# Conformer convolution: one more depthwise tap per tile on TensorE, and a later reciprocal-RMS step on ScalarE and VectorE in the first conv tile

A Trainium2 kernel in raw Bass, reviewed for correctness before it was run.

## The reference

~~~python
import math
import jax, jax.numpy as jnp
from jax import lax
import numpy as np
D_MODEL = 1024
BATCH = 1
SEQ = 512
DEPTH = 1
CHUNK = 64
Q_BLOCK = 128
SB_HEADS = 8
SB_HEAD_DIM = 64
DA_HEADS = 4
DA_HEAD_DIM = 64
SB_WIDTH = SB_HEADS * SB_HEAD_DIM
DA_WIDTH = DA_HEADS * 2 * DA_HEAD_DIM
IN_WIDTH = 3 * SB_WIDTH + 3 * DA_WIDTH
N_BRANCH = 2
ROPE_THETA = 500000.0
ROPE_DIM = DA_HEAD_DIM // 4
D_FF = ((8 * D_MODEL // 3 + 255) // 256) * 256
EPS = 1e-6
NEG_INF = -1e30
def _rmsnorm(x, g):
    xf = x.astype(jnp.float32)
    y = xf * lax.rsqrt(jnp.mean(xf * xf, axis=-1, keepdims=True) + EPS) * g.astype(jnp.float32)
    return y.astype(x.dtype)
def _heads(t, n_heads):
    b, s, _ = t.shape
    return t.reshape(b, s, n_heads, -1).transpose(0, 2, 1, 3)
def _merge_heads(t):
    b, h, s, d = t.shape
    return t.transpose(0, 2, 1, 3).reshape(b, s, h * d)
def _to_blocks(t):
    b, h, s, d = t.shape
    return t.reshape(b, h, s // Q_BLOCK, Q_BLOCK, d).transpose(2, 0, 1, 3, 4)
def _from_blocks(t):
    nb, b, h, qb, d = t.shape
    return t.transpose(1, 2, 0, 3, 4).reshape(b, h, nb * qb, d)
def _partial_rope(t):
    s = t.shape[2]
    pos = jnp.arange(s, dtype=jnp.float32)
    inv_freq = ROPE_THETA ** (-jnp.arange(0, ROPE_DIM, 2, dtype=jnp.float32) / ROPE_DIM)
    ang = pos[:, None] * inv_freq[None, :]
    cos, sin = jnp.cos(ang), jnp.sin(ang)
    tf = t.astype(jnp.float32)
    half = ROPE_DIM // 2
    x1, x2, rest = tf[..., :half], tf[..., half:ROPE_DIM], tf[..., ROPE_DIM:]
    rot = jnp.concatenate([x1 * cos - x2 * sin, x2 * cos + x1 * sin, rest], axis=-1)
    return rot.astype(t.dtype)
def _stick_breaking_attention(q, k, v):
    s_len = q.shape[2]
    nb = s_len // Q_BLOCK
    scale = q.shape[-1] ** -0.5
    kf = k.astype(jnp.float32)
    vf = v.astype(jnp.float32)
    kpos = jnp.arange(s_len)
    def one_block(args):
        qb, t0 = args
        tpos = t0 + jnp.arange(Q_BLOCK)
        mask = kpos[None, :] < tpos[:, None]
        z = jnp.einsum('bhqd,bhkd->bhqk', qb.astype(jnp.float32), kf) * scale
        log_1mb = jnp.where(mask, jax.nn.log_sigmoid(-z), 0.0)
        between = lax.cumsum(log_1mb, axis=3, reverse=True) - log_1mb
        a = jnp.where(mask, jnp.exp(jax.nn.log_sigmoid(z) + between), 0.0)
        return jnp.einsum('bhqk,bhkd->bhqd', a, vf)
    out = lax.map(one_block, (_to_blocks(q), jnp.arange(nb) * Q_BLOCK))
    return _from_blocks(out).astype(v.dtype)
def _diff_attention(q1, q2, k1, k2, v, lam):
    s_len = q1.shape[2]
    nb = s_len // Q_BLOCK
    scale = q1.shape[-1] ** -0.5
    k1f, k2f, vf = k1.astype(jnp.float32), k2.astype(jnp.float32), v.astype(jnp.float32)
    kchunk = jnp.arange(s_len) // CHUNK
    lamf = lam.astype(jnp.float32)
    def one_block(args):
        q1b, q2b, t0 = args
        tchunk = (t0 + jnp.arange(Q_BLOCK)) // CHUNK
        mask = kchunk[None, :] <= tchunk[:, None]
        s1 = jnp.einsum('bhqd,bhkd->bhqk', q1b.astype(jnp.float32), k1f) * scale
        s2 = jnp.einsum('bhqd,bhkd->bhqk', q2b.astype(jnp.float32), k2f) * scale
        p1 = jax.nn.softmax(jnp.where(mask, s1, NEG_INF), axis=-1)
        p2 = jax.nn.softmax(jnp.where(mask, s2, NEG_INF), axis=-1)
        return jnp.einsum('bhqk,bhkd->bhqd', p1 - lamf * p2, vf)
    out = lax.map(one_block, (_to_blocks(q1), _to_blocks(q2), jnp.arange(nb) * Q_BLOCK))
    return _from_blocks(out).astype(v.dtype)
def first_inputs(seed: int = 0) -> dict:
    key = jax.random.key(seed)
    ks = jax.random.split(key, 20)
    L = DEPTH
    def w(k, shape, fan_in):
        return jax.random.normal(k, shape, jnp.float32) * fan_in ** -0.5
    def gain(k, shape):
        return 1.0 + 0.02 * jax.random.normal(k, shape, jnp.float32)
    return {
        "x": jax.random.normal(ks[0], (BATCH, SEQ, D_MODEL), jnp.float32),
        "g_mix": gain(ks[1], (L, D_MODEL)),
        "w_in": w(ks[2], (L, D_MODEL, IN_WIDTH), D_MODEL),
        "g_q": gain(ks[3], (L, DA_HEAD_DIM)),
        "g_k": gain(ks[4], (L, DA_HEAD_DIM)),
        "lam_q1": 0.1 * jax.random.normal(ks[5], (L, DA_HEAD_DIM), jnp.float32),
        "lam_k1": 0.1 * jax.random.normal(ks[6], (L, DA_HEAD_DIM), jnp.float32),
        "lam_q2": 0.1 * jax.random.normal(ks[7], (L, DA_HEAD_DIM), jnp.float32),
        "lam_k2": 0.1 * jax.random.normal(ks[8], (L, DA_HEAD_DIM), jnp.float32),
        "g_sub": gain(ks[9], (L, 2 * DA_HEAD_DIM)),
        "w_branch_a": w(ks[10], (L, SB_WIDTH, D_MODEL), SB_WIDTH),
        "w_branch_b": w(ks[11], (L, DA_WIDTH, D_MODEL), DA_WIDTH),
        "w_gate": w(ks[12], (L, D_MODEL, N_BRANCH * D_MODEL), D_MODEL),
        "b_gate": 0.02 * jax.random.normal(ks[13], (L, N_BRANCH * D_MODEL), jnp.float32),
        "w_out": w(ks[14], (L, D_MODEL, D_MODEL), D_MODEL),
        "g_ffn": gain(ks[15], (L, D_MODEL)),
        "w_ffn_gate": w(ks[16], (L, D_MODEL, D_FF), D_MODEL),
        "w_ffn_up": w(ks[17], (L, D_MODEL, D_FF), D_MODEL),
        "w_ffn_down": w(ks[18], (L, D_FF, D_MODEL), D_FF),
    }
def first_block(x, g_mix, w_in, g_q, g_k, lam_q1, lam_k1, lam_q2, lam_k2, g_sub,
              w_branch_a, w_branch_b, w_gate, b_gate, w_out, g_ffn,
              w_ffn_gate, w_ffn_up, w_ffn_down):
    b, s, _ = x.shape
    for layer in range(DEPTH):
        lambda_init = 0.8 - 0.6 * math.exp(-0.3 * layer)
        h = _rmsnorm(x, g_mix[layer])
        proj = jnp.einsum('bsd,de->bse', h, w_in[layer])
        sb_q, sb_k, sb_v, da_q, da_k, da_v = jnp.split(
            proj, np.cumsum([SB_WIDTH, SB_WIDTH, SB_WIDTH, DA_WIDTH, DA_WIDTH]).tolist(), axis=-1)
        o_a = _stick_breaking_attention(_heads(sb_q, SB_HEADS), _heads(sb_k, SB_HEADS),
                                        _heads(sb_v, SB_HEADS))
        o_a = _merge_heads(o_a)
        qh = _heads(da_q, DA_HEADS)
        kh = _heads(da_k, DA_HEADS)
        vh = _heads(da_v, DA_HEADS)
        q1 = _partial_rope(_rmsnorm(qh[..., :DA_HEAD_DIM], g_q[layer]))
        q2 = _partial_rope(_rmsnorm(qh[..., DA_HEAD_DIM:], g_q[layer]))
        k1 = _partial_rope(_rmsnorm(kh[..., :DA_HEAD_DIM], g_k[layer]))
        k2 = _partial_rope(_rmsnorm(kh[..., DA_HEAD_DIM:], g_k[layer]))
        lam = (jnp.exp(jnp.sum(lam_q1[layer].astype(jnp.float32) * lam_k1[layer].astype(jnp.float32)))
               - jnp.exp(jnp.sum(lam_q2[layer].astype(jnp.float32) * lam_k2[layer].astype(jnp.float32)))
               + lambda_init)
        o_b = _diff_attention(q1, q2, k1, k2, vh, lam)
        o_b = _rmsnorm(o_b, g_sub[layer]) * (1.0 - lambda_init)
        o_b = _merge_heads(o_b.astype(x.dtype))
        gates = jax.nn.sigmoid(jnp.einsum('bsd,de->bse', h, w_gate[layer]) + b_gate[layer])
        gates = gates.reshape(b, s, N_BRANCH, D_MODEL)
        br_a = jnp.einsum('bsc,cd->bsd', o_a, w_branch_a[layer])
        br_b = jnp.einsum('bsc,cd->bsd', o_b, w_branch_b[layer])
        merged = gates[:, :, 0] * br_a + gates[:, :, 1] * br_b
        x = x + jnp.einsum('bsd,de->bse', merged, w_out[layer])
        h2 = _rmsnorm(x, g_ffn[layer])
        ff = jax.nn.silu(jnp.einsum('bsd,df->bsf', h2, w_ffn_gate[layer])) * \
            jnp.einsum('bsd,df->bsf', h2, w_ffn_up[layer])
        x = x + jnp.einsum('bsf,fd->bsd', ff, w_ffn_down[layer])
    return x
DEPTH_2 = 2
N_A_LAYERS = DEPTH_2 // 2
N_B_LAYERS = DEPTH_2 - N_A_LAYERS
CONV_WIDTH = 31
FOX_HEADS = 16
FOX_HEAD_DIM = D_MODEL // FOX_HEADS
MEM_LEN = 256
MEM_HEADS = 4
MEM_HEAD_DIM = D_MODEL // MEM_HEADS
D_FF_2 = 4 * D_MODEL
RMS_EPS = 1e-6
LN_EPS = 1e-5
def rmsnorm(x, g):
    xf = x.astype(jnp.float32)
    y = xf * lax.rsqrt(jnp.mean(xf * xf, axis=-1, keepdims=True) + RMS_EPS)
    return (y * g.astype(jnp.float32)).astype(x.dtype)
def layernorm(x, g, b):
    xf = x.astype(jnp.float32)
    mu = jnp.mean(xf, axis=-1, keepdims=True)
    var = jnp.mean(jnp.square(xf - mu), axis=-1, keepdims=True)
    y = (xf - mu) * lax.rsqrt(var + LN_EPS)
    return (y * g.astype(jnp.float32) + b.astype(jnp.float32)).astype(x.dtype)
def conformer_conv(h, w_pw1, b_pw1, w_dw, b_dw, ln_g, ln_b, w_pw2, b_pw2):
    u = h @ w_pw1 + b_pw1
    a, gate = jnp.split(u, 2, axis=-1)
    u = a * jax.nn.sigmoid(gate)
    u = lax.conv_general_dilated(
        u, w_dw[:, None, :].astype(u.dtype),
        window_strides=(1,), padding=[(CONV_WIDTH - 1, 0)],
        dimension_numbers=("NWC", "WIO", "NWC"),
        feature_group_count=D_MODEL) + b_dw
    u = jax.nn.silu(layernorm(u, ln_g, ln_b))
    return u @ w_pw2 + b_pw2
def fox_attention(h, w_q, w_o, k, v, c_bhs):
    B, S, _ = h.shape
    nb = S // Q_BLOCK
    q = (h @ w_q).reshape(B, nb, Q_BLOCK, FOX_HEADS, FOX_HEAD_DIM).transpose(1, 0, 2, 3, 4)
    c_q = c_bhs.reshape(B, FOX_HEADS, nb, Q_BLOCK).transpose(2, 0, 1, 3)
    key_pos = jnp.arange(S)
    scale = 1.0 / math.sqrt(FOX_HEAD_DIM)
    def block(args):
        qi, ci, i = args
        s = jnp.einsum("bqhd,bkhd->bhqk", qi, k).astype(jnp.float32) * scale
        s = s + (ci[..., :, None] - c_bhs[:, :, None, :])
        q_pos = i * Q_BLOCK + jnp.arange(Q_BLOCK)
        mask = key_pos[None, :] <= q_pos[:, None]
        s = jnp.where(mask[None, None], s, -jnp.inf)
        p = jax.nn.softmax(s, axis=-1)
        return jnp.einsum("bhqk,bkhd->bqhd", p.astype(v.dtype), v)
    out = lax.map(block, (q, c_q, jnp.arange(nb)))
    out = out.transpose(1, 0, 2, 3, 4).reshape(B, S, D_MODEL)
    return out @ w_o
def memory_cross_attention(h, mem_n, w_q, w_k, w_v, w_o):
    B, S, _ = h.shape
    q = (h @ w_q).reshape(B, S, MEM_HEADS, MEM_HEAD_DIM)
    k = (mem_n @ w_k).reshape(B, MEM_LEN, MEM_HEADS, MEM_HEAD_DIM)
    v = (mem_n @ w_v).reshape(B, MEM_LEN, MEM_HEADS, MEM_HEAD_DIM)
    s = jnp.einsum("bshd,bmhd->bhsm", q, k).astype(jnp.float32) / math.sqrt(MEM_HEAD_DIM)
    p = jax.nn.softmax(s, axis=-1)
    o = jnp.einsum("bhsm,bmhd->bshd", p.astype(v.dtype), v).reshape(B, S, D_MODEL)
    return o @ w_o
def sqrelu_mlp(h, w1, w2):
    return jnp.square(jax.nn.relu(h @ w1)) @ w2
def second_inputs(seed: int = 0) -> dict:
    key = jax.random.key(seed)
    ks = iter(jax.random.split(key, 40))
    def nrm(shape, scale):
        return jax.random.normal(next(ks), shape, jnp.float32) * scale
    def gain(shape):
        return 1.0 + nrm(shape, 0.05)
    D = D_MODEL
    return {
        "x": nrm((BATCH, SEQ, D), 1.0),
        "mem": nrm((BATCH, MEM_LEN, D), 1.0),
        "norm_mix_g": gain((DEPTH_2, D)),
        "norm_mem_g": gain((DEPTH_2, D)),
        "norm_memsrc_g": gain((DEPTH_2, D)),
        "norm_ff_g": gain((DEPTH_2, D)),
        "mem_wq": nrm((DEPTH_2, D, D), D ** -0.5),
        "mem_wk": nrm((DEPTH_2, D, D), D ** -0.5),
        "mem_wv": nrm((DEPTH_2, D, D), D ** -0.5),
        "mem_wo": nrm((DEPTH_2, D, D), 0.5 * D ** -0.5),
        "ff_w1": nrm((DEPTH_2, D, D_FF_2), D ** -0.5),
        "ff_w2": nrm((DEPTH_2, D_FF_2, D), 0.5 * D_FF_2 ** -0.5),
        "conv_pw1_w": nrm((N_A_LAYERS, D, 2 * D), D ** -0.5),
        "conv_pw1_b": nrm((N_A_LAYERS, 2 * D), 0.02),
        "conv_dw_w": nrm((N_A_LAYERS, CONV_WIDTH, D), CONV_WIDTH ** -0.5),
        "conv_dw_b": nrm((N_A_LAYERS, D), 0.02),
        "conv_ln_g": gain((N_A_LAYERS, D)),
        "conv_ln_b": nrm((N_A_LAYERS, D), 0.02),
        "conv_pw2_w": nrm((N_A_LAYERS, D, D), 0.5 * D ** -0.5),
        "conv_pw2_b": nrm((N_A_LAYERS, D), 0.02),
        "kv_norm_g": gain((D,)),
        "kvf_w": nrm((D, 2 * D + FOX_HEADS), D ** -0.5),
        "fgate_b": 3.0 + nrm((FOX_HEADS,), 0.5),
        "fox_wq": nrm((N_B_LAYERS, D, D), D ** -0.5),
        "fox_wo": nrm((N_B_LAYERS, D, D), 0.5 * D ** -0.5),
        "final_norm_g": gain((D,)),
    }
def second_block(x, mem, norm_mix_g, norm_mem_g, norm_memsrc_g, norm_ff_g,
              mem_wq, mem_wk, mem_wv, mem_wo, ff_w1, ff_w2,
              conv_pw1_w, conv_pw1_b, conv_dw_w, conv_dw_b, conv_ln_g, conv_ln_b,
              conv_pw2_w, conv_pw2_b,
              kv_norm_g, kvf_w, fgate_b, fox_wq, fox_wo, final_norm_g):
    B, S, D = x.shape
    k = v = c_bhs = None
    for l in range(DEPTH_2):
        if l == N_A_LAYERS:
            hk = rmsnorm(x, kv_norm_g)
            kvf = hk @ kvf_w
            k = kvf[..., :D].reshape(B, S, FOX_HEADS, FOX_HEAD_DIM)
            v = kvf[..., D:2 * D].reshape(B, S, FOX_HEADS, FOX_HEAD_DIM)
            log_f = jax.nn.log_sigmoid((kvf[..., 2 * D:] + fgate_b).astype(jnp.float32))
            c_bhs = jnp.cumsum(log_f, axis=1).transpose(0, 2, 1)
        h = rmsnorm(x, norm_mix_g[l])
        if l < N_A_LAYERS:
            a = l
            x = x + conformer_conv(h, conv_pw1_w[a], conv_pw1_b[a], conv_dw_w[a], conv_dw_b[a],
                                   conv_ln_g[a], conv_ln_b[a], conv_pw2_w[a], conv_pw2_b[a])
        else:
            bl = l - N_A_LAYERS
            x = x + fox_attention(h, fox_wq[bl], fox_wo[bl], k, v, c_bhs)
        h = rmsnorm(x, norm_mem_g[l])
        mem_n = rmsnorm(mem, norm_memsrc_g[l])
        x = x + memory_cross_attention(h, mem_n, mem_wq[l], mem_wk[l], mem_wv[l], mem_wo[l])
        h = rmsnorm(x, norm_ff_g[l])
        x = x + sqrelu_mlp(h, ff_w1[l], ff_w2[l])
    return rmsnorm(x, final_norm_g)
def setup_inputs(seed=0):
    out = dict(first_inputs(seed))
    for name, value in second_inputs(seed + 1).items():
        if name != "x":
            out[name + "_2"] = value
    return out
def reference(
    x, g_mix, w_in, g_q, g_k, lam_q1, lam_k1, lam_q2, lam_k2, g_sub, w_branch_a, w_branch_b,
    w_gate, b_gate, w_out, g_ffn, w_ffn_gate, w_ffn_up, w_ffn_down, mem_2, norm_mix_g_2,
    norm_mem_g_2, norm_memsrc_g_2, norm_ff_g_2, mem_wq_2, mem_wk_2, mem_wv_2, mem_wo_2, ff_w1_2,
    ff_w2_2, conv_pw1_w_2, conv_pw1_b_2, conv_dw_w_2, conv_dw_b_2, conv_ln_g_2, conv_ln_b_2,
    conv_pw2_w_2, conv_pw2_b_2, kv_norm_g_2, kvf_w_2, fgate_b_2, fox_wq_2, fox_wo_2,
    final_norm_g_2,
):
    x = first_block(
        x, g_mix, w_in, g_q, g_k, lam_q1, lam_k1, lam_q2, lam_k2, g_sub, w_branch_a, w_branch_b,
        w_gate, b_gate, w_out, g_ffn, w_ffn_gate, w_ffn_up, w_ffn_down,
    )
    return second_block(
        x, mem_2, norm_mix_g_2, norm_mem_g_2, norm_memsrc_g_2, norm_ff_g_2, mem_wq_2, mem_wk_2,
        mem_wv_2, mem_wo_2, ff_w1_2, ff_w2_2, conv_pw1_w_2, conv_pw1_b_2, conv_dw_w_2,
        conv_dw_b_2, conv_ln_g_2, conv_ln_b_2, conv_pw2_w_2, conv_pw2_b_2, kv_norm_g_2, kvf_w_2,
        fgate_b_2, fox_wq_2, fox_wo_2, final_norm_g_2,
    )
_drawn_inputs = setup_inputs
def setup_inputs(seed=0):
    import zlib
    import numpy as np
    out = dict(_drawn_inputs(seed))
    spreads = {}
    factors = {'g_mix': 2.729,
     'g_q': 4.988,
     'g_k': 6.311,
     'lam_q1': 8.0,
     'lam_k2': 3.271,
     'g_sub': 5.567,
     'b_gate': 8.0,
     'g_ffn': 4.05,
     'norm_mix_g_2': 4.217,
     'norm_mem_g_2': 8.0,
     'norm_memsrc_g_2': 8.0,
     'conv_pw1_b_2': 8.0,
     'conv_dw_b_2': 5.806,
     'conv_ln_g_2': 3.746,
     'conv_ln_b_2': 8.0,
     'conv_pw2_b_2': 3.119,
     'kv_norm_g_2': 7.291,
     'norm_ff_g_2': 3.988}
    for name, (base, spread) in spreads.items():
        noise = np.random.default_rng([zlib.crc32(name.encode()), seed]).standard_normal(out[name].shape)
        drawn = base * np.exp(spread * noise) if base else spread * noise
        out[name] = __import__('jax').numpy.asarray(drawn.astype(out[name].dtype))
    for name, factor in factors.items():
        out[name] = (out[name] * factor).astype(out[name].dtype)
    return out
~~~

## The kernel before

This version passed the check below.

Parts that the change does not touch are left out, as marked.

~~~python
from contextlib import ExitStack
import numpy as np
import concourse.bass as bass
from concourse import mybir
P = 128
T = 512
D = 1024
KD = D // P
QB = T // P
MEM = 256
MB = MEM // P
FF1 = 2816
FF1_TILES = FF1 // P
FF2_GROUPS = 4
SBW = 512
PAIRS = SBW // P
FOX_PAIRS = D // P
FOX_HEADS = 16
MEM_HEADS = 4
TAPS = 31
PE_TAPS = 6
PAD = TAPS - 1
FOX_STEP, FOX_TR, FOX_AV = 1.0, 2.0, 3.0
PE_TAPS_LAST = 16
FIRST_SQUARES = 5
NORM_HOOK = 2.5
EPS = 1e-6
LN_EPS = 1e-5
NEG = -1e30
LAMBDA_INIT = 0.2
F32 = mybir.dt.float32
F32R = mybir.dt.float32r
BF16 = mybir.dt.bfloat16
U16 = mybir.dt.uint16
ALU = mybir.AluOpType
ACT = mybir.ActivationFunctionType
AX = mybir.AxisListType
VECTORS = [("g_mix", 8), ("g_ffn", 8), ("norm_mix_g_2", 16), ("norm_mem_g_2", 16),
           ("norm_memsrc_g_2", 16), ("norm_ff_g_2", 16), ("kv_norm_g_2", 8), ("final_norm_g_2", 8),
           ("conv_ln_g_2", 8), ("conv_ln_b_2", 8), ("conv_dw_b_2", 8), ("conv_pw2_b_2", 8),
           ("b_gate", 16), ("conv_pw1_b_2", 16), ("g_sub", 1)]
COL = {}
_n = 0
for _name, _rows in VECTORS:
    COL[_name] = _n
    _n += _rows
COL["g_q"], COL["g_k"] = _n, _n + 1
TAP_COL = 2 * P
VEC_COLS = 4 * P
def bfloat16_bits(a):
    return (np.ascontiguousarray(a, np.float32).view(np.uint32) >> 16).astype(np.uint16)
def shape_constants():
    i = np.arange(P)
    row, col = i[:, None], i[None, :]
    ident = (row == col).astype(np.float32)
    mean = np.full((P, P), 1.0 / D, np.float32)
    ones = np.ones((P, P), np.float32)
    upto = (row <= col).astype(np.float32)
    always = np.concatenate([ident, mean, ones, upto], 1)
    later = (row > col).astype(np.float32)
    before = (row < col).astype(np.float32)
    half_mean = (row // 64 == col // 64).astype(np.float32) / 64
# ... lines 63 to 114 left out
TOTAL = 8 * PAIRS + 8 + 8 + 8 + 2 * FF1_TILES + 3 * 8 + 6 * KD + 8 + 2 * (16 + 8 * 2 * FF2_GROUPS) \
    + 1 + 3 * FOX_PAIRS + 8
def pick(x, i):
    if isinstance(i, int):
        return x[:, i]
    v = x[:, bass.ds(i, 1)]
# ... lines 121 to 124 left out
def span(x, start, size):
    return x[:, start:start + size] if isinstance(start, int) else x[:, bass.ds(start, size)]
def build(nc, A, out, stop=None):
    with ExitStack() as ctx:
        BASE = (nc.sbuf_base + 63) // 64 * 64
        def at(name, kb, shape, dt=F32):
            return nc.alloc_sbuf_tensor_at("m_" + name, shape, dt, offset=BASE + int(kb * 1024))
        X = at("x", 0, [P, KD, T])
        HH = at("h_hi", 16, [P, KD, T], F32R)
        HL = at("h_lo", 32, [P, KD, T], F32R)
        RAW = at("raw", 48, [P, 2, KD, P])
        WH = at("w_hi", 56, [P, 2, KD, P], F32R)
        WL = at("w_lo", 64, [P, 2, KD, P], F32R)
        XN = at("x_rows", 80, [P, QB, D])
        GATES = at("gates", 80, [P, 16, T])
        OAH = at("oa_hi", 112, [P, PAIRS, T], F32R)
        OAL = at("oa_lo", 120, [P, PAIRS, T], F32R)
        OBH = at("ob_hi", 128, [P, PAIRS, T], F32R)
        OBL = at("ob_lo", 136, [P, PAIRS, T], F32R)
        FH = at("f_hi", 80, [P, 8, T], F32R)
        FL = at("f_lo", 96, [P, 8, T], F32R)
        SG = at("f_gate", 112, [P, 2, T])
        F = at("f_full", 116, [P, 2, T])
        MNH = [at(f"mn_hi{i}", 112 + 16 * i, [P, KD, MEM], F32R) for i in range(2)]
        MNL = [at(f"mn_lo{i}", 120 + 16 * i, [P, KD, MEM], F32R) for i in range(2)]
        CV = at("conv", 80, [P, KD, T])
        UP = at("padded", 96, [P, PAD + T])
        DIAG = at("tap_diagonals", 99, [P, PE_TAPS_LAST, P])
        MROWS = at("mem_rows", 186, [P, MB, D])
        CA = at("conv_a", 186, [P, T])
        CG = at("conv_g", 188, [P, T])
        MVT = at("mem_vt", 190, [P, 2, MEM])
        CSUM = at("conv_sum", 192, [P, T])
        LZ = at("conv_odd", 182, [P, T])
        LG = at("ln_gate", 194, [P, T])
        LY = at("ln_y", 196, [P, T])
        OH = at("o_hi", 112, [P, KD, T], F32R)
        OL = at("o_lo", 128, [P, KD, T], F32R)
        MQ = at("mem_q", 80, [P, 8, T])
        YG = at("y_gained", 16, [P, KD, T])
        YR = at("y_rows", 112, [P, QB, D])
        HKH = at("hk_hi", 112, [P, KD, T], F32R)
        HKL = at("hk_lo", 128, [P, KD, T], F32R)
        FOH = at("fox_o_hi", 80, [P, KD, T], F32R)
        FOL = at("fox_o_lo", 96, [P, KD, T], F32R)
        KT = [at(f"mem_k{i}", 144 + 16 * i, [P, KD, MEM]) for i in range(2)]
        MV = [at(f"mem_v{i}", 152 + 16 * i, [P, MB, D]) for i in range(2)]
        MGH = at("merged_hi", 144, [P, KD, T], F32R)
        MGL = at("merged_lo", 160, [P, KD, T], F32R)
        MX = at("mem_cols", 144, [P, KD, MEM])
        ACCM = at("mem_sumsq", 152, [P, MEM])
        RSM = at("mem_rs", 153, [P, MEM])
        LATER = at("later", 144, [P, P])
        BEFORE = at("before", 144.5, [P, P])
        HALF_MEAN = at("half_mean", 145, [P, P])
        TURN = at("turn", 145.5, [P, P])
        COS = at("cos", 146, [P, T])
        SIN = at("sin", 148, [P, T])
        SP = at("sb_softplus", 164, [P, QB, T])
        P1 = at("da_p1", 164, [P, 2, T])
        P2 = at("da_p2", 168, [P, 2, T])
        SQD = at("da_sq", 172, [P, 2, T])
# ... lines 187 to 190 left out
        QN, KN, VN, Q, K, V, ON = staging("a", 150)
        FQN, FKN, FVN, FQ, FK, FV, FON = staging("fox", 144)
        CP = at("fox_c", 158, [P, T], BF16)
        ACC = at("sumsq", 176, [P, T])
        SQ = at("sq", 178, [P, T])
        RS = at("rs", 180, [P, T])
        H32 = at("h_full", 182, [P, 2, T])
        AT = at("sb_a", 186, [P, QB, T])
        SB_STARTS = [P * t * (t + 1) // 2 for t in range(QB + 1)]
        T1 = at("sb_t", 194, [P, SB_STARTS[QB]])
        UNSEEN = at("unseen", 184, [P, P], BF16)
        PT = at("da_pt", 186, [P, 2, T])
# ... lines 203 to 205 left out
        RSD = [RSD0, RSD1]
        ST = at("stats", 199, [P, 64])
        SEL = at("fox_sel", 186, [P, FOX_HEADS, P], BF16)
        FP = at("fox_p", 190, [P, 2, T])
        FPT = at("fox_pt", 194, [P, 2, T])
        LF = at("log_f", 190, [P, 4, T])
        LFT = at("log_f_rows", 159, [P, QB, 16])
        MP = at("mem_p", 186, [P, 2, MEM])
        MPT = at("mem_pt", 188, [P, 2, MEM])
        MON = at("mem_o", 190, [P, QB, MEM])
        CON = at("con", 200, [P, 4, P])
        NAR = at("narrow", 202, [P, 3, P], BF16)
        VEC = at("vec", 202.75, [P, VEC_COLS])
        SMALL = at("small", 204.75, [P, 64])
        VROWS = at("vec_rows", 190, [P, 4, P])
        LAMS = at("lams", 186, [P, 4, 64])
        IDENT, MEAN, ONES, UPTO = (CON[:, i, :] for i in range(4))
        IDENTB, NEG_CHUNK, NEG_CAUSAL = (NAR[:, i, :] for i in range(3))
        LAM, GSUB, FGB, EPSC, EPSL = (SMALL[:, i:i + 1] for i in range(5))
        BANKS = [ctx.enter_context(nc.psum_tensor(f"bank{i}", [P, 512], F32)) for i in range(8)]
        GB = BANKS[0:2]
        SBK = BANKS[2:6]
        OB, TR = BANKS[6], BANKS[7]
        class Sems:
            def __init__(self):
                self.made = {}
            def __getattr__(self, name):
                if name not in self.made:
                    self.made[name] = ctx.enter_context(nc.semaphore(name))
# ... lines 235 to 238 left out
        W = {n: A[n].rearrange("l (k p) n -> l p k n", p=P) for n in
# ... lines 240 to 242 left out
        KVF = A["kvf_w_2"].rearrange("(k p) n -> p k n", p=P)
        block = ctx.enter_context(nc.Block())
        @block.sync
        def _(sp):
            U = Units()
# ... lines 248 to 254 left out
            def unit(w, col, k0=0, nk=KD, width=P):
                h = nk - 4
                c = slice(col, col + width) if isinstance(col, int) else bass.ds(col, width)
                load((0, w[:, k0:k0 + 4, c]), (4, w[:, k0 + 4:k0 + 4 + h, c]))
            sp.dma_start(CON[:], A["always"].rearrange("p (a b) -> p a b", b=P)).then_inc(s.con_in, 16)
# ... lines 260 to 397 left out
        def _(act):
            U = Units()
# ... lines 400 to 415 left out
            def to(dst, staged, scale=1.0):
# ... lines 417 to 419 left out
                return f
            def norm(eps=EPSC, dst=None, src=TR):
                if dst is None:
                    act.wait_ge(s.ms, norms[0] + 1)
# ... lines 424 to 467 left out
            act.wait_ge(s.eps, 2)
            norm()
            def group(evacs, pieces):
                for j, e in enumerate(evacs):
# ... lines 472 to 482 left out
            def sb_pieces(p, prev):
                def size(e, t):
                    def f():
                        w = (t + 1) * P
                        act.wait_ge(s.sb_z, p * 8 + (4 * e + t + 1))
                        if t == 0 and (e == 1 or not isinstance(p, int) or p > 0):
                            act.wait_ge(s.sb_s, p * 8 + 4 * e)
                        act.activation(T1[:, SB_STARTS[t]:SB_STARTS[t + 1]], SBK[t][:, 0:w], ACT.Abs)
# ... lines 491 to 587 left out
                    def merged(bank, free):
                        act.wait_ge(s.mg_f, m + 1)
                        act.activation(pick(MGH, m), pick(GATES, m), ACT.Copy).then_inc(s.mg_hi, 1)
                    step(merged, [act.drain, sigmoids])
            def idle(units):
                with U.loop(act, units // 2, 2):
                    step(None)
                    step(None)
            last_sums([(COL["g_ffn"], HH, HL)])
            norm()
            done = 0
            for tiles1 in (8, 8, 6):
                with U.loop(act, tiles1 // 2, 4) as i:
                    for j in range(2):
                        def silu(bank, free):
                            act.wait_ge(s.ff_scaled, i * 2 + (done + j + 1))
                            act.activation(SG[:, j, :], SG[:, j, :], ACT.Silu).then_inc(s.ff_gate, 1)
                        def hidden(bank, free):
                            act.wait_ge(s.ff_full, i * 2 + (done + j + 1))
                            act.activation(pick(FH, i * 2 + j), F[:, j, :], ACT.Copy).then_inc(s.ff_hi, 1)
                        step(silu)
                        step(hidden)
                done += tiles1
                if done == tiles1:
                    for k in range(KD // 2):
                        act.wait_ge(s.mem_turned, k + 1)
                        act.activation(MX[:, 2 * k:2 * k + 2, :].rearrange("p a b -> p (a b)"), SBK[k][:], ACT.Copy)\
                            .then_inc(s.mem_cols, 1)
                    idle(8)
                elif done < FF1_TILES:
                    norm(dst=RSM)
                    idle(8)
            def memory_high(m):
                def f():
                    for layer in range(2):
                        act.activation(pick(MNH[layer], m), pick(MX, m), ACT.Identity,
                                       scale=span(VEC[:], m + COL["norm_memsrc_g_2"] + KD * layer, 1)).then_inc(s.mn_hi, 1)
                return [f]
            act.wait_ge(s.ff_lo, FF1_TILES)
            act.wait_ge(s.mem_normed, KD)
            last_sums([(COL["norm_mix_g_2"], HH, HL)], memory_high)
            norm()
            def conv_steps(m):
                def key(layer):
                    def f(bank, free):
                        act.activation(pick(KT[layer], m), bank[:, 0:MEM], ACT.Copy).then_inc(free, 1)
                    return f
                def value(layer):
                    def f(bank, free):
                        act.activation(MVT[:, layer, :], bank[:, 0:MEM], ACT.Copy).then_inc(s.mv_cols, 1)
                        act.drain().then_inc(free, 1)
                    return f
                def diagonals(first, last):
                    def f():
                        if isinstance(m, int):
                            return
                        for j in range(first, last):
                            c = TAP_COL + KD * (TAPS - PE_TAPS + j)
                            act.activation(DIAG[:, j, :], IDENT, ACT.Identity, scale=span(VEC[:], m + (c - 1), 1))\
                                .then_inc(s.cv_diag, 1)
                    return f
                def g(bank, free):
                    act.wait_ge(s.cv_g, m + 1)
                    act.activation(CG[:], CG[:], ACT.Sigmoid, bias=span(VEC[:], m + COL["conv_pw1_b_2"] + KD, 1))\
                        .then_inc(s.cv_sig, 1)
                def value_rows(layer):
                    def f():
                        act.wait_ge(s.mv_turned, m * 2 + (layer + 1))
                        o = MV[layer][:, :, m * P:(m + 1) * P] if isinstance(m, int) \
                            else MV[layer][:, :, bass.ds(m * P, P)]
                        act.activation(o, TR[:, 0:MEM].rearrange("p (a b) -> p a b", b=P), ACT.Copy)\
                            .then_inc(s.mv_rows, 1)
                    return f
                step(key(0), [diagonals(0, PE_TAPS)])
                step(value(0))
                step(key(1))
                step(value(1))
                step(None, [value_rows(0)])
                step(g, [value_rows(1)])
            def last_diagonals(first, last, done):
                for j in range(first, last):
                    c = TAP_COL + KD * (TAPS - PE_TAPS_LAST + j) + KD - 1
                    act.activation(DIAG[:, j, :], IDENT, ACT.Identity, scale=VEC[:, c:c + 1]).then_inc(done, 1)
            conv_steps(0)
            last_diagonals(PE_TAPS, PE_TAPS_LAST, s.cv_diag_last)
            with U.loop(act, KD - 1, 6) as i:
                conv_steps(i + 1)
            last_diagonals(0, PE_TAPS, s.cv_diag)
            for k in range(KD):
                act.wait_ge(s.ln_c, k + 1)
                if k >= 2:
                    act.wait_ge(s.ln_sq_used, k - 1)
                act.activation((LG, CA)[k % 2][:], CV[:, k, :], ACT.Square).then_inc(s.ln_sq, 1)
            norm(eps=EPSL, src=OB)
            for k in range(KD):
                act.wait_ge(s.ln_t, k + 1)
                if k >= 2:
                    act.wait_ge(s.ln_lo, k - 1)
                act.activation((LY, CG)[k % 2][:], H32[:, k % 2, :], ACT.Silu,
                               bias=VEC[:, COL["conv_ln_b_2"] + k:COL["conv_ln_b_2"] + k + 1]).then_inc(s.ln_y, 1)
                act.drain()
                act.activation(OH[:, k, :], (LY, CG)[k % 2][:], ACT.Copy).then_inc(s.ln_hi, 1)
            last_sums([(COL["norm_mem_g_2"], HH, HL)])
            def memory_pieces(layer, n):
                y = 16 * layer + 4 * n
                def ex(b):
                    act.wait_ge(s.me_nm, y + b + 1)
                    act.activation(MP[:, b % 2, :], SBK[b % 2][:, 0:MEM], ACT.Exp, scale=1.0 / 16,
                                   bias=ST[:, b:b + 1], accum_out=ST[:, 8 + b:9 + b]).then_inc(s.me_exp, 1)
                def pt(b):
                    act.wait_ge(s.me_tr, y + b + 1)
                    act.activation(MPT[:, b % 2, :], TR[:, 0:MEM], ACT.Copy).then_inc(s.me_pt, 1)
                def oh():
                    for t, bank in enumerate((TR, SBK[3])):
                        act.wait_ge(s.me_ot, 8 * layer + 2 * n + t + 1)
                        act.activation(OH[:, 2 * n + t, :], bank[:], ACT.Copy).then_inc(s.me_oh, 1)
                return [lambda: ex(0), lambda: ex(1), lambda: pt(0), lambda: ex(2), lambda: pt(1),
# ... lines 705 to 738 left out
            for layer in range(2):
                norm()
                memory_attention(layer)
                last_sums([(COL["norm_ff_g_2"] + KD * layer, HH, HL)])
                norm()
                if layer == 1:
                    mlp(None)
                    break
                mlp([(COL["kv_norm_g_2"], HKH, HKL), (COL["norm_mix_g_2"] + KD, HH, HL)])
                norm()
                def forget(bank, free):
                    l = [LF[0:FOX_HEADS, i, :] for i in range(4)]
# ... lines 751 to 799 left out
        def _(dve):
            U = Units()
# ... lines 802 to 806 left out
            def step(evac, before=()):
# ... lines 808 to 813 left out
                if n + 2 < TOTAL:
                    split(n + 2)
            def normed():
                dve.wait_ge(s.rs, norms[0] + 1)
                norms[0] += 1
# ... lines 819 to 859 left out
            highs[0] += KD
            normed()
            def current(qn, kn, q, k, staged, z, zper, cur, p):
                def f():
                    dve.wait_ge(staged, p * 3 + 2)
                    if not isinstance(p, int) or p > 0:
                        dve.wait_ge(z, p * zper)
                    dve.tensor_copy(q[:], qn[:]).then_inc(cur, 1)
# ... lines 868 to 885 left out
            def sb_pieces(p, prev, more=True):
                def sp(e, t):
                    def f():
                        j = QB - 1 - t
                        if t == 0:
                            dve.wait_ge(s.sb_l, p * 2 + (e + 1))
                            if e == 1 or not isinstance(p, int) or p > 0:
                                dve.wait_ge(s.sb_av, p * 2 + e)
                        z, l = SBK[t][:, 0:T - j * P], T1[:, SB_STARTS[t]:SB_STARTS[t + 1]]
# ... lines 895 to 1048 left out
                        step(residual(m, final, bias, gains, base))
                        dve.tensor_scalar(YG[:, m, :], X[:, m, :],
                                          VEC[:, COL["final_norm_g_2"] + m:COL["final_norm_g_2"] + m + 1], None,
                                          ALU.mult).then_inc(s.y_gained, 1)
                    return
                with U.loop(dve, 4, 2) as i:
                    for j in range(2):
                        m = i * 2 + j
                        step(residual(m, final, bias, gains, base), pieces(m) if pieces else ())
            def memory_low(m):
                def f():
                    for layer in range(2):
                        dve.wait_ge(s.mn_hi, m * 2 + (layer + 1))
                        dve.scalar_tensor_tensor(out=pick(MNL[layer], m), in0=pick(MX, m),
                                                 scalar=span(VEC[:], m + COL["norm_memsrc_g_2"] + KD * layer, 1),
                                                 in1=pick(MNH[layer], m).bitcast(F32), op0=ALU.mult,
                                                 op1=ALU.subtract).then_inc(s.mn_lo, 1)
                return [f]
            to_stream(gains=[(COL["g_ffn"], HH, HL)])
            normed()
            done = 0
            for tiles1 in (8, 8, 6):
                with U.loop(dve, tiles1 // 2, 4) as i:
                    for j in range(2):
                        def hidden(bank, free):
                            f = F[:, j, :]
                            dve.wait_ge(s.ff_gate, i * 2 + (done + j + 1))
                            dve.tensor_tensor(f, SG[:, j, :], bank[:], ALU.mult).then_inc(free, 1)
                            dve.drain()
                            dve.tensor_tensor(f, f, RS[:], ALU.mult).then_inc(s.ff_full, 1)
                            dve.drain()
                            dve.wait_ge(s.ff_hi, i * 2 + (done + j + 1))
                            dve.tensor_tensor(pick(FL, i * 2 + j), f, pick(FH, i * 2 + j).bitcast(F32),
                                              ALU.subtract).then_inc(s.ff_lo, 1)
                        step(scaled(SG[:, j, :], None, s.ff_scaled))
                        step(hidden)
                done += tiles1
                if done < FF1_TILES:
                    to_stream(final=False)
                else:
                    to_stream(gains=[(COL["norm_mix_g_2"], HH, HL)], pieces=memory_low)
            normed()
            dve.memset(UP[:, 0:PAD], 0.0)
            TW = ST
            DVE_TAPS = TAPS - PE_TAPS
            def weights_of(m):
                v = VEC[:, TAP_COL:TAP_COL + TAPS * KD].rearrange("p (j k) -> p j k", k=KD)
                w = v[:, :, m:m + 1] if isinstance(m, int) else v[:, :, bass.ds(m, 1)]
                dve.tensor_copy(TW[:, 0:TAPS].rearrange("p (j k) -> p j k", k=1), w)
                dve.tensor_copy(TW[:, TAPS:TAPS + 1], span(VEC[:], m + COL["conv_dw_b_2"], 1))
                dve.drain()
            def taps(first, last):
                for j in range(first, last):
                    x = UP[:, j:j + T]
                    y = (LY, LZ)[j % 2][:]
                    if j == 0:
                        dve.tensor_scalar(y, x, TW[:, 0:1], TW[:, TAPS:TAPS + 1], ALU.mult, ALU.add)
                    elif j == 1:
                        dve.tensor_scalar(y, x, TW[:, 1:2], None, ALU.mult)
                    else:
                        if j % 2 == 0 or j == first:
                            dve.drain()
                        dve.scalar_tensor_tensor(out=y, in0=x, scalar=TW[:, j:j + 1], in1=y,
                                                 op0=ALU.mult, op1=ALU.add)
            def tile_done(m):
                dve.drain()
                dve.tensor_tensor(LY[:], LY[:], LZ[:], ALU.add)
                dve.drain()
                dve.wait_ge(s.cv_pe, m + 1)
                dve.tensor_tensor(pick(CV, m), LY[:], SBK[0][:], ALU.add).then_inc(s.cv_tile, 1)
                dve.drain()
            def conv_steps(m, prev):
                cut = [0, 2, 6, 10, 14, 20, DVE_TAPS]
                def gated():
                    up = UP[:, PAD:PAD + T]
                    dve.wait_ge(s.cv_sig, m + 1)
                    dve.scalar_tensor_tensor(out=up, in0=CA[:], scalar=span(VEC[:], m + COL["conv_pw1_b_2"], 1),
                                             in1=CG[:], op0=ALU.add, op1=ALU.mult).then_inc(s.cv_u, 1)
                    dve.drain()
                def chunk(j):
                    def f():
                        if prev is None:
                            return
                        if j == 0:
                            weights_of(prev)
                        taps(cut[j], cut[j + 1])
                    return f
                step(None, [chunk(0)])
                step(None, [chunk(1)])
                step(None, [chunk(2)])
                step(None, [chunk(3)])
                step(scaled(CA[:]), [chunk(4)])
                step(scaled(CG[:], None, s.cv_g), [chunk(5)])
                if prev is not None:
                    tile_done(prev)
                gated()
            conv_steps(0, None)
            with U.loop(dve, KD - 1, 6) as i:
                conv_steps(i + 1, i)
            weights_of(KD - 1)
            taps(0, TAPS - PE_TAPS_LAST)
            tile_done(KD - 1)
            dve.wait_ge(s.ln_mean, 1)
            for k in range(KD):
                dve.tensor_tensor(CV[:, k, :], CV[:, k, :], TR[:], ALU.subtract).then_inc(s.ln_c, 1)
            def ln_low(k):
                dve.wait_ge(s.ln_hi, k + 1)
                dve.tensor_tensor(OL[:, k, :], (LY, CG)[k % 2][:], OH[:, k, :].bitcast(F32), ALU.subtract)\
                    .then_inc(s.ln_lo, 1)
            def ln_scaled(k):
                if k >= 2:
                    dve.wait_ge(s.ln_y, k - 1)
                g = COL["conv_ln_g_2"] + k
                dve.scalar_tensor_tensor(out=H32[:, k % 2, :], in0=CV[:, k, :], scalar=VEC[:, g:g + 1], in1=RS[:],
                                         op0=ALU.mult, op1=ALU.mult).then_inc(s.ln_t, 1)
            normed()
            ln_scaled(0)
            ln_scaled(1)
            for k in range(KD):
                if k + 2 < KD:
                    ln_scaled(k + 2)
                ln_low(k)
            to_stream(bias=COL["conv_pw2_b_2"], gains=[(COL["norm_mem_g_2"], HH, HL)])
            normed()
            def memory_pieces(layer, n):
                y = 16 * layer + 4 * n
                def mx(b):
                    dve.wait_ge(s.me_s, y + b + 1)
                    dve.reduce_max(ST[:, 4 + b:5 + b], SBK[b % 2][:, 0:MEM], AX.X)
                    dve.drain()
                    dve.tensor_scalar(ST[:, b:b + 1], ST[:, 4 + b:5 + b], -1.0 / 16, None, ALU.mult)\
                        .then_inc(s.me_nm, 1)
                def on():
# ... lines 1182 to 1229 left out
            for layer in range(2):
                memory_attention(layer)
                to_stream(gains=[(COL["norm_ff_g_2"] + KD * layer, HH, HL)])
                normed()
                if layer == 1:
                    mlp(())
                    break
                mlp([(COL["kv_norm_g_2"], HKH, HKL), (COL["norm_mix_g_2"] + KD, HH, HL)])
                normed()
                def forget(bank, free):
                    dve.tensor_tensor(LF[0:FOX_HEADS, 2, :], bank[0:FOX_HEADS, :], RS[0:FOX_HEADS, :], ALU.mult)\
# ... lines 1241 to 1307 left out
                to_stream(gains=[(COL["norm_mem_g_2"] + KD, HH, HL)])
                normed()
            dve.wait_ge(s.y_copied, QB)
            dve.wait_ge(s.y_rs, 1)
# ... lines 1312 to 1316 left out
        def _(pe):
            U = Units()
# ... lines 1319 to 1349 left out
            def mean_of(acc, done):
                pe.matmul(TR[:, 0:acc.shape[1]], MEAN, acc[:], start=True, stop=True).then_inc(done, 1)
            def norm():
                pe.wait_ge(s.sumsq, norms[0] + 1)
                norms[0] += 1
# ... lines 1355 to 1361 left out
            def first_unit(hi, lo, gains=1, which=0):
                base = lows[0]
                lows[0] += KD * gains
                full(hi, lo, lambda k: pe.wait_ge(s.xg_lo, base + k * gains + which + 1), {NORM_HOOK: [norm]})
            pe.wait_ge(s.con_in, 16)
            pe.wait_ge(s.x_in, 16 * QB)
# ... lines 1368 to 1399 left out
            def sb_av(p, e):
                def f():
                    pe.wait_ge(s.sb_x, p * 8 + (4 * e + 4))
                    pe.wait_ge(s.sb_v, p + 1)
                    if e == 0 and (not isinstance(p, int) or p > 0):
                        pe.wait_ge(s.sb_on, p)
                    for b in range(QB):
# ... lines 1407 to 1418 left out
            def sb_hooks(p, prev):
                def vt():
                    if not isinstance(p, int) or p > 0:
                        pe.wait_ge(s.sb_out, p)
                    turned(VN, s.sb_staged, p * 3 + 3, s.sb_vt)()
                def z(e, t):
                    def f():
                        i, j, r = 4 * e + t, QB - 1 - t, 64 * e
                        pe.wait_ge(s.sb_cur, p * 2 + 2)
                        if e == 1 or not isinstance(p, int) or p > 0:
                            pe.wait_ge(s.sb_d, p * 8 + (i - 3))
                        pe.matmul(SBK[t][:, 0:T - j * P], K[r:r + 64, j * P:(j + 1) * P], Q[r:r + 64, j * P:T],
# ... lines 1431 to 1451 left out
            def da_hooks(n, prev):
                def vt():
                    if isinstance(n, int) and n == 0:
                        pe.wait_ge(s.sb_out, PAIRS)
                    else:
                        pe.wait_ge(s.da_out, n)
                    turned(VN, s.da_staged, n * 3 + 3, s.da_vt)()
                def bd(t):
                    def f():
                        pe.wait_ge(s.da_sq, n * 2 + (t + 1))
                        if t == 0 and isinstance(n, int) and n == 0:
                            pe.wait_ge(s.sb_d, PAIRS * 8)
                        pe.matmul(SBK[t][:], HALF_MEAN[:], SQD[:, t, :], start=True, stop=True).then_inc(s.da_ms, 1)
# ... lines 1465 to 1495 left out
                def av(b):
                    def f():
                        pe.wait_ge(s.da_pt, n * 4 + (b + 1))
                        if b == 0 and (not isinstance(n, int) or n > 0):
                            pe.wait_ge(s.da_on, n)
                        for j in range(b + 1):
# ... lines 1502 to 1591 left out
                        full(HH, HL)
                if done == 0:
                    pe.wait_ge(s.mem_in, 16)
                    for k in range(KD // 2):
                        for i in range(2):
                            for b in range(MB):
                                last = turn(SBK[k][:, i * MEM + b * P:i * MEM + (b + 1) * P],
                                            MROWS[:, b, (2 * k + i) * P:(2 * k + i + 1) * P])
                        last.then_inc(s.mem_turned, 1)
                elif done == 8:
                    pe.wait_ge(s.mem_sumsq, 1)
                    mean_of(ACCM, s.mem_ms)
                square(FH, FL, s.ff_lo, done, tiles1)
                done += tiles1
            def value_hook(m, layer):
                def f():
                    pe.wait_ge(s.mv_cols, m * 2 + (layer + 1))
                    if not (isinstance(m, int) and m == 0 and layer == 0):
                        pe.wait_ge(s.mv_rows, m * 2 + layer)
                    for b in range(MB):
                        last = turn(TR[:, b * P:(b + 1) * P], MVT[:, layer, b * P:(b + 1) * P])
                    last.then_inc(s.mv_turned, 1)
                return f
            def taps_of(m, first, last, n=PE_TAPS):
                def f():
                    if first == 0:
                        pe.wait_ge(s.cv_u, m + 1)
                        pe.wait_ge(s.cv_diag, m * PE_TAPS + PE_TAPS)
                        if n > PE_TAPS:
                            pe.wait_ge(s.cv_diag_last, n - PE_TAPS)
                    for j in range(first, last):
                        k = TAPS - n + j
                        mm = pe.matmul(SBK[0][:], DIAG[:, j, :], UP[:, k:k + T], start=(j == 0), stop=(j == n - 1))
                    if last == n:
                        mm.then_inc(s.cv_pe, 1)
                return f
            def conv_units(m, prev):
                full(MNH[0], MNL[0], n=MEM)
                first = {2: [norm]} if prev is None else {}
                for j, (layer, hooks) in enumerate(((0, first), (1, {3: [value_hook(m, 0)]}), (1, {}))):
                    if prev is not None:
                        c = PE_TAPS // 3
                        hooks = hooks | {1: [taps_of(prev, c * j, c * (j + 1))]}
                    full(MNH[layer], MNL[layer], n=MEM, hooks=hooks)
                if prev is None:
                    pe.wait_ge(s.xg_lo, lows[0])
                full(HH, HL)
                full(HH, HL, hooks={0: [value_hook(m, 1)]})
            pe.wait_ge(s.mn_lo, 2 * KD)
            lows[0] += KD
            conv_units(0, None)
            with U.loop(pe, KD - 1, 6) as i:
                conv_units(i + 1, i)
            taps_of(KD - 1, 0, PE_TAPS_LAST, PE_TAPS_LAST)()
            pe.wait_ge(s.ln_sum, 1)
            mean_of(CSUM, s.ln_mean)
            for k in range(KD):
                pe.wait_ge(s.ln_sq, k + 1)
                mm = pe.matmul(OB[:], MEAN, (LG, CA)[k % 2][:], start=(k == 0), stop=(k == KD - 1))
                mm.then_inc(s.ms if k == KD - 1 else s.ln_sq_used, 1)
            square(OH, OL, s.ln_lo, 0)
            def memory_hooks(layer, n, first):
                y = 16 * layer + 4 * n
                def sc(b):
                    def f():
                        if b == 0:
                            pe.wait_ge(s.me_q, 8 * layer + 2 * n + 2)
                        if b >= 2:
                            pe.wait_ge(s.me_exp, y + b - 1)
                        for t in range(2):
                            last = pe.matmul(SBK[b % 2][:, 0:MEM], MQ[:, 2 * n + t, b * P:(b + 1) * P],
                                             KT[layer][:, 2 * n + t, :], start=(t == 0), stop=(t == 1))
                        last.then_inc(s.me_s, 1)
                    return f
                def tr(b):
                    def f():
                        pe.wait_ge(s.me_exp, y + b + 1)
                        if b == 0 and n > 0:
                            pe.wait_ge(s.me_out, 8 * layer + 2 * n)
                        elif b > 0:
                            pe.wait_ge(s.me_pt, y + b)
                        for j in range(MB):
                            last = turn(TR[:, j * P:(j + 1) * P], MP[:, b % 2, j * P:(j + 1) * P])
                        last.then_inc(s.me_tr, 1)
# ... lines 1676 to 1720 left out
            for layer in range(2):
# ... lines 1722 to 1739 left out
                def fox_hooks(p, prev):
                    def vt():
                        if not isinstance(p, int) or p > 0:
                            pe.wait_ge(s.fx_out, p)
                        turned(FVN, s.fx_staged, p * 3 + 3, s.fx_vt)()
# ... lines 1745 to 1768 left out
                    def av(x):
                        def f():
                            e, b = x // 4, x % 4
                            pe.wait_ge(s.fx_pt, p * 8 + (x + 1))
                            if x == 0 and (not isinstance(p, int) or p > 0):
                                pe.wait_ge(s.fx_on, p)
                            for j in range(b + 1):
# ... lines 1776 to 1810 left out
def kernel(**inputs):
# ... lines 1812 to 1816 left out
    for name, a in (inputs | constants).items():
        a = np.ascontiguousarray(a)
        arrays[f"in_{name}"] = a
        aps[name] = nc.dram_tensor(f"in_{name}", a.shape, mybir.dt.from_np(a.dtype), kind="ExternalInput").ap()
    out = nc.dram_tensor("out_x", (1, T, D), F32, kind="ExternalOutput").ap()
# ... lines 1822 to 1825 left out
~~~

## The change

The change rebalances the depthwise convolution by giving TensorE seven of the 31 taps per tile through diagonal matmuls, which leaves VectorE 24. The seven taps are spread over three memory-projection units with `PE_TAPS * j // 3` bounds. It also stops ScalarE and VectorE from stalling on the mix norm at the start of the phase. The first four units project the memory and do not need `RS`, so `norm()` moves behind the first key and value evacuations, and `normed()` moves to just before the first `scaled(CA[:])`.

~~~diff
--- before.py
+++ after.py
@@ -17,9 +17,9 @@
 FOX_PAIRS = D // P
 FOX_HEADS = 16
 MEM_HEADS = 4
 TAPS = 31
-PE_TAPS = 6
+PE_TAPS = 7
 PAD = TAPS - 1
 FOX_STEP, FOX_TR, FOX_AV = 1.0, 2.0, 3.0
 PE_TAPS_LAST = 16
 FIRST_SQUARES = 5
@@ -625,9 +625,8 @@
                 return [f]
             act.wait_ge(s.ff_lo, FF1_TILES)
             act.wait_ge(s.mem_normed, KD)
             last_sums([(COL["norm_mix_g_2"], HH, HL)], memory_high)
-            norm()
             def conv_steps(m):
                 def key(layer):
                     def f(bank, free):
                         act.activation(pick(KT[layer], m), bank[:, 0:MEM], ACT.Copy).then_inc(free, 1)
@@ -659,8 +658,10 @@
                             .then_inc(s.mv_rows, 1)
                     return f
                 step(key(0), [diagonals(0, PE_TAPS)])
                 step(value(0))
+                if isinstance(m, int):
+                    norm()
                 step(key(1))
                 step(value(1))
                 step(None, [value_rows(0)])
                 step(g, [value_rows(1)])
@@ -1086,9 +1087,8 @@
                 if done < FF1_TILES:
                     to_stream(final=False)
                 else:
                     to_stream(gains=[(COL["norm_mix_g_2"], HH, HL)], pieces=memory_low)
-            normed()
             dve.memset(UP[:, 0:PAD], 0.0)
             TW = ST
             DVE_TAPS = TAPS - PE_TAPS
             def weights_of(m):
@@ -1136,8 +1136,10 @@
                 step(None, [chunk(0)])
                 step(None, [chunk(1)])
                 step(None, [chunk(2)])
                 step(None, [chunk(3)])
+                if prev is None:
+                    normed()
                 step(scaled(CA[:]), [chunk(4)])
                 step(scaled(CG[:], None, s.cv_g), [chunk(5)])
                 if prev is not None:
                     tile_done(prev)
@@ -1629,10 +1631,9 @@
                 full(MNH[0], MNL[0], n=MEM)
                 first = {2: [norm]} if prev is None else {}
                 for j, (layer, hooks) in enumerate(((0, first), (1, {3: [value_hook(m, 0)]}), (1, {}))):
                     if prev is not None:
-                        c = PE_TAPS // 3
-                        hooks = hooks | {1: [taps_of(prev, c * j, c * (j + 1))]}
+                        hooks = hooks | {1: [taps_of(prev, PE_TAPS * j // 3, PE_TAPS * (j + 1) // 3)]}
                     full(MNH[layer], MNL[layer], n=MEM, hooks=hooks)
                 if prev is None:
                     pe.wait_ge(s.xg_lo, lows[0])
                 full(HH, HL)
~~~

## The check

The check is the build for the chip, then a run in the instruction-level simulator with its race detector on. The run must end, and the outputs must be finite and agree with the reference within bounds. The ways it can end:

A. it passes
B. a data race: two accesses to the same memory (SBUF, PSUM or DRAM) that nothing orders, a PSUM bank conflict among them
C. a semaphore race: a wait that different increments can meet, or an increment or clear that is not ordered with a wait and can change what the wait sees
D. deadlock or hang: instructions wait on each other for ever, whether the build finds the cycle, the simulator stops, or the run times out
E. NaN or inf turns up in an output or on the way
F. wrong values: finite, but they differ from the reference by more than the check allows
G. a read of memory that was never written or still holds another tile's data, or an access out of bounds
H. the build refuses the kernel: no space, an operand or instruction that the hardware rules do not allow, or a check of the builder such as low-precision accumulation
I. the chip stops the program with an error

## The review, before the run

**Tap split.** The bounds for j = 0, 1, 2 are 0..2, 2..4 and 4..7, contiguous and complete. `first == 0` holds only for the first piece and `last == n` only for the third, so `cv_pe` rises once per tile. The last window is `UP[:, 30:542]`, and `UP` is 542 wide. Safe.

**Diagonal counts.** The loop gives 7 trips × 7 = 49 increments of `cv_diag`, and `last_diagonals(0, PE_TAPS, ...)` brings it to 56. The waits are 7i + 7 in the loop and 7·7 + 7 = 56 for the last tile. `cv_diag_last` gets 16 − 7 = 9 and is waited for at `n - PE_TAPS` = 9. Loop slots 0..6 and early slots 7..15 are disjoint.

**Reuse of `DIAG`.** ScalarE rewrites slots 0..6 at the next trip's first step. By then it has passed `act.wait_ge(s.cv_g, m + 1)`, which follows unit 5, while TensorE reads the taps in units 1 to 3. Safe.

**VectorE taps.** `DVE_TAPS` = 24 and the last chunk is 20..24. The even/odd accumulators and the drains still hold. The last tile keeps 15 + 16.

**`UP` memset.** It no longer follows `normed()`, and `UP` overlaps `FL`. The last residual in `to_stream` already depends on TensorE's final down-projection unit, so the reads of `FL` are finished. Safe.

**`RS`.** The first use in this phase is `step(scaled(CA[:]), ...)`, which comes after the moved `normed()`. TensorE issues its mean in unit 1 without needing the later ScalarE step, so no cycle appears.

**Bank `TR` in the first tile.** This is the doubtful place.
- TensorE unit 1 carries `first = {2: [norm]}`, which puts the mean square in `TR` and raises `ms`.
- TensorE unit 2 carries `{3: [value_hook(m, 0)]}`, which transposes into `TR[:, 0:256]`.
- ScalarE `norm()` reads `TR` (`src=TR`) to make `RS`.

For m = 0, layer 0, the hook skips the `mv_rows` wait. Its only visible wait is `pe.wait_ge(s.mv_cols, 1)`. That increment comes from `value(0)`: `act.activation(pick... MVT[:, layer, :] ...)` in effect, the copy of unit 1's bank into `MVT`.

In the old order ScalarE ran `norm()`, `key(0)`, `value(0)`. So `mv_cols` ≥ 1 implied that the read of `TR` was over. VectorE's `normed()` also stood before step 0, whose `split(n + 2)` supplies unit 2's weights, which gave a second chain through `rs`.

In the new order ScalarE runs `key(0)`, `value(0)`, `norm()`. `mv_cols` reaches 1 before `TR` is read. VectorE performs steps 0 to 3, and so the splits for units 2 to 5, before it waits for `rs`. Both chains are gone.

Other possible orderings do not help. Unit 2 needs the bank freed by `key(0)`, and even unit 3 needs only the drain inside `value(0)`; both precede the new `norm()`. `mv_turned` orders only the later `value_rows`. Nothing makes the transposes wait for ScalarE's read.

After `mv_cols`, ScalarE still has a drain and a 512-column activation to run, while TensorE is in unit 2. The two may land close together. A late read would take transposed V in place of the mean square in 256 columns, but the missing order is enough for a race detector. The Trainium skill's PSUM page states that a TensorE write and a ScalarE access to one bank and quadrant must be kept apart, since the hardware does not arbitrate. A cure would be a wait on `rs` in the first `value_hook`, or `norm()` before `value(0)`.

**Least trust:** `value_hook(0, 0)` against the moved `norm()` on `TR`.

The helper bodies left out (`full`, `step`, the rest of `norm`) could hold another wait, though the unit order leaves little room for one.

A 10%, B 81%, C 2%, D 2%, E 1%, F 3%, G 0.5%, H 0.5%, I 0%.

Forecast: B.

## The result

The version failed with a data race.

~~~text
PsumBankConflict: PSUM bank conflict (core 0): Activation READ(bank7) and the earlier PE WRITE(bank7) both use PSUM bank 7, partitions 0-31, and nothing orders them: the earlier instruction is PE instruction #3508 and engine Activation is only synchronized with PE instructions through #3482. Two engines may not access one 2048-byte PSUM bank within the same 32-partition quadrant at the same time, reads included and whether or not their bytes overlap (here partitions 0-127 on PE and 0-127 on Activation): the bank is one single-ported RAM per partition and the hardware does not arbitrate. On trn2 the NEFF runs to completion and NRT reports TRAINIUM_NC_ERROR_TYPE_PSUM_COLLISION (NRT_EXEC_COMPLETED_WITH_ERR, code 1004), a colliding read can return corrupted data and a colliding Activation or DVE write is mostly dropped; measured for every pairing of a PE write, an Activation read or write and a DVE read or write in one block, clean across quadrants and across banks. Order the two with a semaphore wait, or put them on different banks. (neuron-cc's scheduler fences such pairs, in a pass concourse does not run; Tile serializes the accesses to each PSUM bank.)
Prior Instruction I-10883 :  PE Matmult out=[dt.float32@bank7_set+128:[[512, 128], [1, 128]]] in=[dt.float32@m_con_143_set:[[512, 128], [1, 128]], dt.float32@m_mem_vt_75_set+128:[[512, 128], [1, 128]]] start_tensor_calc=True stop_tensor_calc=True is_transpose=True tile_size=(128, 128) tile_position=(0, 0)  update:S[mv_turned]++1
Current Instruction I-3149 : ACT Activation wait:S[ms]>=3 out=[dt.float32@m_rs_125_set:[[512, 128], [1, 512]]] in=[dt.float32@bank7_set:[[512, 128], [1, 512]], dt.float32@m_small_146_set+3:[[64, 128], [1, 1]], 1, 0] func=ActivationFunctionType.Ln 
~~~

## The repair

A later version passed the same check. Against the failing version:

~~~diff
--- before.py
+++ after.py
@@ -1604,18 +1604,20 @@
                     pe.wait_ge(s.mem_sumsq, 1)
                     mean_of(ACCM, s.mem_ms)
                 square(FH, FL, s.ff_lo, done, tiles1)
                 done += tiles1
             def value_hook(m, layer):
                 def f():
                     pe.wait_ge(s.mv_cols, m * 2 + (layer + 1))
                     if not (isinstance(m, int) and m == 0 and layer == 0):
                         pe.wait_ge(s.mv_rows, m * 2 + layer)
+                    else:
+                        pe.wait_ge(s.rs, norms[0])
                     for b in range(MB):
                         last = turn(TR[:, b * P:(b + 1) * P], MVT[:, layer, b * P:(b + 1) * P])
                     last.then_inc(s.mv_turned, 1)
                 return f
             def taps_of(m, first, last, n=PE_TAPS):
                 def f():
                     if first == 0:
                         pe.wait_ge(s.cv_u, m + 1)
                         pe.wait_ge(s.cv_diag, m * PE_TAPS + PE_TAPS)
~~~

## Why

**The two accesses.** The tool names a PE transpose into `bank7_set+128` from `m_mem_vt_75_set+128`, updating `mv_turned`, and an Activation `Ln` that waits for `ms` ≥ 3 and reads all 512 columns of bank 7 into `m_rs`.

- Bank 7 is `TR` (`OB, TR = BANKS[6], BANKS[7]`). Offset 128 in both operands is b = 1 and layer 0 of `turn(TR[:, b * P:(b + 1) * P], MVT[:, layer, b * P:(b + 1) * P])`. This is the last transpose of a layer-0 `value_hook`.
- The `Ln` is the third ScalarE `norm()` that waits for `ms`. The first follows `act.wait_ge(s.eps, 2)`, the second precedes the feed-forward, and the third is the moved one. `norm(dst=RSM)` skips that wait.

**The missing order.** In the first conv tile, TensorE unit 1 carries `first = {2: [norm]}` and leaves the mean square in `TR`. Unit 2 carries `value_hook(m, 0)`, which overwrites `TR[:, 0:256]`. For m = 0 and layer 0 the hook skips `mv_rows`, so its one visible wait is `mv_cols` ≥ 1, raised by ScalarE's `value(0)`.

Before the change ScalarE ran `norm()`, then `key(0)`, then `value(0)`. A raised `mv_cols` therefore meant that `TR` had been read, although no wait named that fact. A second chain ran through VectorE, where `normed()` stood before step 0, whose `split(n + 2)` feeds unit 2.

The change removed both. ScalarE now runs `key(0)`, `value(0)`, `norm()`, so `mv_cols` reaches 1 before the read. VectorE now passes steps 0 to 3 before it waits for `rs`.

The tool reports the transpose (#3508) as the earlier access, while ScalarE is synchronized with PE only through #3482. This fits a `norm()` whose waits reach no further than unit 1.

**The repair.** The `else` branch adds `pe.wait_ge(s.rs, norms[0])` in exactly the case that skipped `mv_rows`. TensorE's `norm` hook in unit 1 has already raised its own `norms[0]` to 3, the same value that VectorE's `normed()` waits for here. So both transposes come after the `Ln`. This is a real cure, because it restores the order between reader and overwriter.

It makes no cycle. In code order TensorE emits the mean in unit 1 and the new wait in unit 2. In the printed code of this phase, ScalarE's `norm()` needs the mean and the two evacuations before it, all from units 0 and 1; the rest of `norm` is left out, and the passing run fits this.

Layer 1 needs nothing more: it waits for `mv_rows` ≥ 1, which ScalarE raises after `norm()`. Loop trips have a register m and still take the `mv_rows` branch.

The repair leaves the seven-tap split, the diagonal counts, the moved `normed()` and the `UP` memset as they were, and that version passed. The tap split, the diagonal counts and the memset did not cause the failure. The moved `normed()` had a part in it, because its move took away the second chain; with the new wait it is harmless.

**Not settled.** The tool stopped at the conflict, so no run shows whether `RS` would have been numerically wrong. The line where `norm` raises `rs` is left out; the passing run fits its being at or after the `Ln`. Moving `norm()` before `value(0)` should also restore the order; not run.

## On a chip

Yes, it can do harm: the Trainium skill's PSUM page says that a TensorE write and a ScalarE read in one bank and quadrant at the same time end in status 1004, mostly with wrong data in the read. By the code, even a read that is merely late, without overlap, would take transposed memory values in place of the mean square in 256 columns of `RS`. No run on a chip is shown.

## The review in hindsight

The review was right in letter and place. The deciding step was to follow `TR` through the first tile and ask what `mv_cols` ≥ 1 still implies once `norm()` stands behind `value(0)`: "`mv_cols` reaches 1 before `TR` is read." It also checked that the second chain, through VectorE's `normed()` and the weight splits, had gone with the same change. That closed the likeliest way out.

The first of the two cures it named, a wait on `rs` in the first `value_hook`, is the one the repair uses.

One small flaw is in the quoting: "`act.activation(pick... MVT[:, layer, :] ...)` in effect" is not a line of the kernel. The copy is `act.activation(MVT[:, layer, :], bank[:, 0:MEM], ACT.Copy).then_inc(s.mv_cols, 1)`.

## What to carry to other kernels

When an instruction moves later in one engine's stream, list every semaphore that the instructions it moved behind raise, and ask what other engines took those semaphores to mean. An order that rests only on the position of a read before some later increment vanishes when the read moves behind that increment. Look hardest at the first trip, where a hook skips its usual wait: `value_hook(0, 0)` had no `mv_rows` wait to fall back on. For a shared PSUM bank, check that the next writer waits, directly or through a chain, on a semaphore raised on or after completion of the last read.
